# A change to a kernel

A Trainium2 kernel in Tile for eight cores. Each change is traced through the code before it is run; then its result is given, and at the end why.

## The inputs

From the reference program:

~~~python
D_MODEL = 1024
BATCH = 1
SEQ = 256
DEPTH = 2
D_MIX = D_MODEL
RG_WIDTH = D_MIX // 2
RG_BLOCKS = 8
RG_BLOCK = RG_WIDTH // RG_BLOCKS
CONV_W = 4
RG_C = 8.0
A_MIN = 0.9
A_MAX = 0.999
NSA_WIDTH = D_MIX - RG_WIDTH
HEAD_DIM = 64
N_HEADS = NSA_WIDTH // HEAD_DIM
N_KV = 2
HPG = N_HEADS // N_KV
KV_WIDTH = N_KV * HEAD_DIM
ROPE_DIM = HEAD_DIM // 4
ROPE_THETA = 500000.0
CMP_LEN = 32
CMP_STRIDE = 16
CMP_HIDDEN = 2 * HEAD_DIM
SEL_LEN = 64
SEL_TOPN = 16
WINDOW = 512
N_BRANCH = 3
Q_BLOCK = 128
EPS = 1e-6
NEG = -1e30
BIG = 1e30
N_IN = 2 * RG_WIDTH + 2 * NSA_WIDTH + 6 * KV_WIDTH + N_BRANCH * N_HEADS
kernel_name = "hybrid_rglru_nsa_parallel_heads"
_drawn_inputs = setup_float32
def setup_float32(seed: int = 0) -> dict:
    key = jax.random.key(0)
    ks = jax.random.split(key, 20)
    f32 = jnp.float32
    n = jax.random.normal
    a0 = jax.random.uniform(ks[10], (DEPTH, RG_WIDTH), f32, A_MIN, A_MAX)
    s0 = a0 ** (1.0 / RG_C)
    return {
        "x": n(ks[0], (BATCH, SEQ, D_MODEL), f32),
        "norm_g": 1.0 + 0.02 * n(ks[1], (DEPTH, D_MODEL), f32),
        "w_in": n(ks[2], (DEPTH, D_MODEL, N_IN), f32) * D_MODEL ** -0.5,
        "conv_w": n(ks[3], (DEPTH, CONV_W, RG_WIDTH), f32) * CONV_W ** -0.5,
        "conv_b": 0.01 * n(ks[4], (DEPTH, RG_WIDTH), f32),
        "rg_wr": n(ks[5], (DEPTH, RG_BLOCKS, RG_BLOCK, RG_BLOCK), f32) * RG_BLOCK ** -0.5,
        "rg_br": 0.01 * n(ks[6], (DEPTH, RG_WIDTH), f32),
        "rg_wi": n(ks[7], (DEPTH, RG_BLOCKS, RG_BLOCK, RG_BLOCK), f32) * RG_BLOCK ** -0.5,
        "rg_bi": 0.01 * n(ks[8], (DEPTH, RG_WIDTH), f32),
        "rg_lambda": jnp.log(s0) - jnp.log1p(-s0),
        "q_norm_g": 1.0 + 0.02 * n(ks[9], (DEPTH, HEAD_DIM), f32),
        "k_norm_g": 1.0 + 0.02 * n(ks[11], (DEPTH, N_BRANCH, HEAD_DIM), f32),
        "cmp_pe_k": 0.02 * n(ks[12], (DEPTH, CMP_LEN, HEAD_DIM), f32),
        "cmp_w1_k": n(ks[13], (DEPTH, CMP_LEN * HEAD_DIM, CMP_HIDDEN), f32) * (CMP_LEN * HEAD_DIM) ** -0.5,
        "cmp_w2_k": n(ks[14], (DEPTH, CMP_HIDDEN, HEAD_DIM), f32) * CMP_HIDDEN ** -0.5,
        "cmp_pe_v": 0.02 * n(ks[15], (DEPTH, CMP_LEN, HEAD_DIM), f32),
        "cmp_w1_v": n(ks[16], (DEPTH, CMP_LEN * HEAD_DIM, CMP_HIDDEN), f32) * (CMP_LEN * HEAD_DIM) ** -0.5,
        "cmp_w2_v": n(ks[17], (DEPTH, CMP_HIDDEN, HEAD_DIM), f32) * CMP_HIDDEN ** -0.5,
        "w_out": n(ks[18], (DEPTH, D_MIX, D_MODEL), f32) * D_MIX ** -0.5,
    }
def setup_float32(seed=0):
    import zlib
    import numpy as np
    out = dict(_drawn_inputs(seed))
    spreads = {}
    factors = {'norm_g': 5.013,
     'rg_br': 8.0,
     'rg_bi': 8.0,
     'q_norm_g': 8.0,
     'k_norm_g': 8.0,
     'cmp_pe_k': 8.0,
     'cmp_pe_v': 8.0,
     'conv_b': 2.727}
    for name, (base, spread) in spreads.items():
        noise = np.random.default_rng([zlib.crc32(name.encode()), seed]).standard_normal(out[name].shape)
        drawn = base * np.exp(spread * noise) if base else spread * noise
        out[name] = __import__('jax').numpy.asarray(drawn.astype(out[name].dtype))
    for name, factor in factors.items():
        out[name] = (out[name] * factor).astype(out[name].dtype)
    return out
def setup_inputs():
    return {k: jnp.asarray(v).astype(jnp.bfloat16) for k, v in setup_float32(0).items()}
~~~

## The kernel

This version passes the check below. Lines that stand in the diff are not repeated here, as marked.

~~~python
import numpy as np
import ml_dtypes
import concourse.bass as bass
from concourse import mybir
BF = mybir.dt.bfloat16
F32 = mybir.dt.float32
F32R = mybir.dt.float32r
AF = mybir.ActivationFunctionType
ALU = mybir.AluOpType
AX = mybir.AxisListType
G8 = [list(range(8))]
EPS = 1e-6
CLAMP = -43.0
def input_shard_spec():
    return {}
def _tables():
    pos = np.arange(256, dtype=np.float64)
    inv = 500000.0 ** (-np.arange(8, dtype=np.float64) / 8)
    ch = np.arange(128) % 64
    def cs(p):
        c = np.ones((128, len(p)))
        s = np.zeros((128, len(p)))
        for i in range(128):
            if ch[i] < 16:
                a = p * inv[ch[i] % 8]
                c[i], s[i] = np.cos(a), np.sin(a)
# ... lines 27 to 32 stand in the diff
            rot[m + 8, m] = -1.0
        elif ch[m] < 16:
            rot[m - 8, m] = 1.0
# ... lines 36 to 56 stand in the diff
    qtr = pid % 4
    from contextlib import ExitStack
    with ExitStack() as st:
        P = st.enter_context(tc.sbuf_pool(name="sb", bufs=1))
        PP = st.enter_context(tc.psum_pool(name="ps", bufs=8))
        cnt = [0]
        def sb(shape, dt, name):
            cnt[0] += 1
            return P.tile(shape, dt, name=f"{name}_{cnt[0]}")
        def ps(shape, name, dt=F32):
            cnt[0] += 1
# ... lines 68 to 144 stand in the diff
                sp.dma_start(out=wo[a * 64:(a + 1) * 64],
                             in_=ins["w_out"][l, a * 512:(a + 1) * 512, bass.ds(pid * 128, 128)].rearrange("(r p) n -> p r n", p=64))
            D["o"] = wo
# ... lines 148 to 174 stand in the diff
        sp8 = sb([64, 2], F32, "sp8")
# ... lines 176 to 228 stand in the diff
            act(ln_[:], ssq[:], AF.Ln, scale=1.0 / 1024, bias=epsb[:])
            act(rn[:], ln_[:], AF.Exp, scale=-0.5)
            ve.tensor_scalar(te[:], ssq[:], EPS / 1024, EPS * EPS, op0=ALU.mult, op1=ALU.add)
# ... lines 232 to 239 stand in the diff
                for xx in ((xh, xl) if two else (xh,)):
                    for k in range(8):
                        pe.matmul(pt, w(k), xx[:, k], start=(n == 0), stop=(n == tot - 1))
                        n += 1
            pc = ps([128, 256], "pc")
            proj(pc[:], lambda k: D["kc"][:, k], True)
# ... lines 246 to 264 stand in the diff
                for j in range(32):
                    if j < 16:
                        pe.matmul(ph[:, 0:16], D["w1"][:, j], src[:, 0:16, j], start=(n == 0), stop=(n == 63), skip_group_check=True)
                    else:
                        pe.matmul(ph[:, 1:17], D["w1"][:, j], src[:, 2:18, j - 16], start=False, stop=(n == 63), skip_group_check=True)
                    n += 1
            sqk = sb([128, 256], F32R, "sqk")
            act(sqk[:], pk[:], AF.Square)
            pm = ps([128, 256], "pm")
            pe.matmul(pm[:], blk_r, sqk[:], start=True, stop=False)
            pe.matmul(pm[:], one_r, dt_[:].rearrange("p a b -> p (a b)"), start=False, stop=True)
            lk = sb([128, 256], F32, "lk")
# ... lines 277 to 292 stand in the diff
            act(sqq[:], pq[0:64], AF.Square)
            pqm = ps([128, 2, 2], "pqm")
            for t in range(2):
                pe.matmul(pqm[:, t], sqq[:, t * 128:(t + 1) * 128], blk_r[0:64, 0:2], start=True, stop=True)
            rq = sb([128, 2], F32, "rq")
# ... lines 298 to 304 stand in the diff
            two_n = l == 0
            for t in range(2):
                pt = ps([128, 132], "pn")
                n = 0
                for xx in ((xh, xl) if two_n else (xh,)):
                    for k in range(8):
                        pe.matmul(pt[:, 0:131], xx[:, k, t * 128:(t + 1) * 128], D["n"][:, k, 0:131],
                                  start=(n == 0), stop=(n == (15 if two_n else 7)))
                        n += 1
                pn.append(pt)
            vv = sb([128, 2, 192], F32R, "vv")
            bg = sb([128, 2, 3], F32, "bg")
            for t in range(2):
                act(vv[:, t, 64:192], pn[t][:, 0:128], AF.Copy, scale=rn[:, t:t + 1])
                act(vv[:, t, 0:64], pn[t][:, 64:128], AF.Copy, scale=rn[:, t:t + 1])
                ve.tensor_scalar(bg[:, t], pn[t][:, 128:131], rn[:, t:t + 1], CLAMP, op0=ALU.mult, op1=ALU.max)
            def sigmoid(o, v, shape):
                e = sb(shape, F32, "sge")
                act(e[:], v, AF.Exp, scale=-1.0)
                act(e[:], e[:], AF.Ln, bias=1.0)
                act(o, e[:], AF.Exp, scale=-1.0)
            sg = sb([128, 2, 3], F32, "sg")
            sigmoid(sg[:], bg[:], [128, 2, 3])
            h0 = sb([64, 17], F32, "h0")
            ve.tensor_copy(h0[:], ph[:, 0:17])
            cst = sb([64, 1], F32, "cst")
            ve.tensor_tensor(cst[:], h0[:, 0:1], h0[:, 16:17], op=ALU.add)
            hz = sb([64, 16], F32, "hz")
            ve.tensor_scalar(hz[:], h0[:, 1:17], cst[:], None, op0=ALU.add)
            hc = sb([64, 16], F32, "hc")
            ve.tensor_scalar(hc[:], hz[:], CLAMP, None, op0=ALU.max)
            hg = sb([64, 16], F32, "hg")
            sigmoid(hg[:], hc[:], [64, 16])
            hs = sb([64, 16], F32, "hs")
            ve.tensor_tensor(hs[:], hz[:], hg[:], op=ALU.mult)
            hpay = sb([64, 2, 16], BF, "hpay")
            ve.tensor_copy(hpay[:, 0], hs[:])
            ve.tensor_tensor(hpay[:, 1], hs[:], hpay[:, 0], op=ALU.subtract)
            hall = sb([64, 8, 32], BF, "hall")
            with tc.collective(replica_groups=G8, shared_outs=[hall[:]], sems=1, stream=f"h{l}") as cc:
                (rs,) = cc.sems
                inc = cc.remote_dma_broadcast_einops(hall[:], hpay[:].rearrange("p a b -> p (a b)"), remote_sem=rs, repeat="R p f -> S p R f")
                cc.wait_inc(rs, inc, acquire=[hall[:]])
            Pt, ssum = [], sb([128, 2, 3], F32, "ssum")
            nb = sb([128, 2, 3], F32, "nb")
            for t in range(2):
                kk = 128 * (t + 1)
                s_ps = ps([128, 2, kk], "sps")
                for b, qt in enumerate((qs_t, qw_t)):
                    pe.matmul(s_ps[:, b], qt[:, t * 128:(t + 1) * 128], kh[:, 0:kk], start=True, stop=False)
                    pe.matmul(s_ps[:, b, t * 128:kk], ident_b, mask_b, start=False, stop=True)
                ve.tensor_reduce(nb[:, t, 0:2], s_ps[:], op=ALU.max, axis=AX.X, negate=True)
                ve.tensor_scalar(nb[:, t, 0:2], nb[:, t, 0:2], rq[:, t:t + 1], None, op0=ALU.mult)
                pr_ = sb([128, 2, kk], F32R, "P")
                for b in range(2):
                    act(pr_[:, b], s_ps[:, b], AF.Exp, scale=rq[:, t:t + 1], bias=nb[:, t, b:b + 1], accum_out=ssum[:, t, b:b + 1])
                Pt.append(pr_)
            pg = ps([128, 256], "pg")
            proj(pg[:], lambda k: D["g"][:, k], l == 0)
# ... lines 364 to 386 stand in the diff
            a2 = sb([64, 256], F32, "a2")
            act(a_[:], rs_[:, 0], AF.Exp, scale=sp8[:, l:l + 1])
            act(a2[:], rs_[:, 0], AF.Exp, scale=sp16[:, l:l + 1])
            ve.tensor_scalar(a2[:], a2[:], 0.99999994, None, op0=ALU.min)
# ... lines 391 to 403 stand in the diff
            pts = sb([128, 2, 2, 256], F32R, "pts")
            for t in range(2):
                ve.reciprocal(coef[:, t, 0:2], ssum[:, t, 0:2])
# ... lines 407 to 413 stand in the diff
                        pe.matmul(ptp[:, c, b], Pt[t][:, b, c * 128:(c + 1) * 128], dg[:, b], start=True, stop=True)
                for c in range(t + 1):
                    o_ = pts[:, c, :, t * 128:(t + 1) * 128]
                    if c == 0:
                        ve.tensor_copy(o_, ptp[:, c])
                    else:
                        act(o_, ptp[:, c], AF.Copy)
            hsel = sb([64, 4, 32], BF, "hsel")
            ve.tensor_copy(hsel[:], hall[:, bass.ds(grp * 4, 4)])
            pkc = ps([64, 16], "pkc")
            pvc = ps([16, 128], "pvc")
            n = 0
            for i in range(4):
                for a in range(2):
                    hh = hsel[:, i, a * 16:(a + 1) * 16]
                    pe.matmul(pkc[:], D["w2"][:, i, 0:64], hh, start=(n == 0), stop=(n == 7))
                    n += 1
            n = 0
            for i in range(4):
                for a in range(2):
                    hh = hsel[:, i, a * 16:(a + 1) * 16]
                    pe.matmul(pvc[:], hh, D["w2"][:, i], start=(n == 0), stop=(n == 7))
                    n += 1
            vc = sb([16, 128], F32R, "vc")
            act(vc[:], pvc[:], AF.Copy)
            sqc = sb([64, 16], F32R, "sqc")
            act(sqc[:], pkc[:], AF.Square)
            pcm = ps([64, 16], "pcm")
            pe.matmul(pcm[:], blk_r[0:64, 0:64], sqc[:], start=True, stop=True)
# ... lines 443 to 455 stand in the diff
                act(pc_[:], sc_ps[:], AF.Exp, scale=rq[:, t:t + 1], bias=nb[:, t, 2:3], accum_out=ssum[:, t, 2:3])
# ... lines 457 to 463 stand in the diff
            for t in range(2):
                py = ps([128, 128], "py")
                n = 0
                for c in range(t + 1):
                    for b in range(2):
                        lo = 0 if b == 0 else 64
                        pe.matmul(py[:], vv[:, c, lo:lo + 128], pts[:, c, b, t * 128:(t + 1) * 128], start=(n == 0), stop=False)
                        n += 1
                pe.matmul(py[:], vc[:], ptc_s[:, t], start=False, stop=True)
                ve.tensor_tensor(Y[64:128, t * 128:(t + 1) * 128], py[64:128], gs[64:128, t * 128:(t + 1) * 128], op=ALU.mult)
            Ya = sb([128, 8, 256], BF, "Ya")
            with tc.collective(replica_groups=G8, shared_outs=[Ya[:]], sems=1, stream=f"y{l}") as cc:
                (rs,) = cc.sems
                inc = cc.remote_dma_broadcast_einops(Ya[:], Y[:], remote_sem=rs, repeat="R p f -> S p R f")
                cc.wait_inc(rs, inc, acquire=[Ya[:]])
            if l == 0:
                po_ = ps([128, 256], "po")
                for t in range(2):
# ... lines 482 to 488 stand in the diff
                xha = sb([128, 8, 256], BF, "xha")
                with tc.collective(replica_groups=G8, shared_outs=[xha[:]], sems=1, stream="xh") as cc:
                    (rs,) = cc.sems
                    inc = cc.remote_dma_broadcast_einops(xha[:], xph[:], remote_sem=rs, repeat="R p f -> S p R f")
                    cc.wait_inc(rs, inc, acquire=[xha[:]])
                ve.scalar_tensor_tensor(xpl[:, 0:256], po_[:], g2, xph[:], op0=ALU.mult, op1=ALU.subtract)
                xsq = sb([128, 256], F32R, "xsq")
                act(xsq[:], po_[:], AF.Square)
                x2 = sb([128, 256], F32R, "x2")
                ve.tensor_copy(x2[:], po_[:])
                pss = ps([128, 2, 2], "pss")
                for t in range(2):
                    pe.matmul(pss[:, t], xsq[:, t * 128:(t + 1) * 128], one_r[:, 0:2], start=True, stop=True)
                ve.tensor_copy(xpl[:, 256:258], pss[:, :, 0])
                ve.tensor_tensor(xpl[:, 258:260], pss[:, :, 0], xpl[:, 256:258], op=ALU.subtract)
                xla = sb([128, 8, 260], BF, "xla")
                with tc.collective(replica_groups=G8, shared_outs=[xla[:]], sems=1, stream="xl") as cc:
                    (rs,) = cc.sems
                    inc = cc.remote_dma_broadcast_einops(xla[:], xpl[:], remote_sem=rs, repeat="R p f -> S p R f")
                    cc.wait_inc(rs, inc, acquire=[xla[:]])
                xh = xha
                xl = xla[:, :, 0:256]
                ssq = sb([128, 2], F32, "ssq2")
                ve.tensor_reduce(ssq[:], xla[:, :, 256:260].rearrange("p r (a t) -> p t r a", a=2), op=ALU.add, axis=AX.XY)
            else:
                fin = sb([128, 2, 128], BF, "fin")
                fa = sb([128, 2, 8, 128], BF, "fa")
                for t in range(2):
                    pf = ps([128, 128], "pf")
                    pe.matmul(pf[:], x2[:, t * 128:(t + 1) * 128], id_r, start=True, stop=False)
                    for r in range(8):
                        pe.matmul(pf[:], Ya[:, r, t * 128:(t + 1) * 128], D["o"][:, r], start=False, stop=(r == 7))
                    act(fin[:, t], pf[:], AF.Copy)
                with tc.collective(replica_groups=G8, shared_outs=[fa[:]], sems=1, stream="f") as cc:
                    (rs,) = cc.sems
                    inc = cc.remote_dma_broadcast_einops(fa[:], fin[:], remote_sem=rs, repeat="R p t f -> S p t R f")
                    cc.wait_inc(rs, inc, acquire=[fa[:]])
                sp.dma_start(out=out[0].rearrange("(t p) n -> p t n", p=128), in_=fa[:].rearrange("p t r f -> p t (r f)"))
~~~

## The check

Each version is built for the chip and then run in the instruction-level simulator with its race detector on. The run must end, and the outputs must be finite and agree with the reference within bounds. A version can fail by a data race, a semaphore race, a deadlock, NaN or inf, wrong values, a read of memory that it has not written, or a refusal by the build. The simulator fills memory that was never written with NaN and refuses most reads of bytes that still belong to an earlier tile. Tile gives a tile its slot at its first write; tiles of one tag take their slots in the order in which the code first writes them, while other ready work may be reordered; a deadlock over slots is found when the kernel is built. The race detector takes semaphore waits and drains, with what follows from them, as order. Queue order serves between TensorE's matmuls and transposes, except in the row-tile case below; on another engine it does not order a compute instruction's write after an earlier compute instruction's read, whatever the distance. It also counts as data races, when nothing orders them, two engines on one PSUM bank and 32-partition quadrant, reads included; two matmuls from different row tiles of one tiling mode into one bank and quadrant; and two Pool instructions in which different Q7 cores both read or both write the same 16 partitions, the cores being counted from each operand's start partition. A wait on an engine's compute instruction covers its earlier compute instructions. Most reads of SBUF or PSUM bytes last written under another tensor's name are refused, padding included.

## Change 1, to the kernel above

~~~diff
--- before.py
+++ after.py
@@ -27,6 +27,7 @@
         return c, s
     C, S = cs(pos)
     Cc, Sc = cs(np.arange(16) * 16.0 + 31.0)
+    f = np.concatenate([C, Cc, S, Sc], axis=1)[:16].astype(np.float32)
     rot = np.zeros((128, 128))
     for m in range(128):
         if ch[m] < 8:
@@ -36,21 +37,19 @@
     ident = np.eye(128)
     blk = np.kron(np.eye(2), np.ones((64, 64))) / 64.0
     ones = np.ones((128, 128))
-    f = np.concatenate([C, S, Cc, Sc, rot, ident, blk, ones], axis=1).astype(np.float32)
     mask = np.where(np.arange(128)[None, :] <= np.arange(128)[:, None], 0.0, -1e30)
     t = np.arange(256)
     ce = np.arange(16) * 16 + 31
     cm = np.where(((ce[None, :] <= t[:, None]) | (t[:, None] < 31)) & (np.arange(16)[None, :] < 15), 0.0, -1e30)
-    b = np.concatenate([ident, mask, cm[:128], cm[128:]], axis=1).astype(ml_dtypes.bfloat16)
-    valid = (t >= 31).astype(np.float32).reshape(2, 128).T.copy()
-    return f, b, valid
+    b = np.concatenate([ident, rot, ident, blk, ones, mask, cm[:128], cm[128:],
+                        (t >= 31).astype(float).reshape(2, 128).T], axis=1).astype(ml_dtypes.bfloat16)
+    return f, b
 def kernel(tc, ins, outs):
     nc = tc.nc
     out = outs[0]
-    f_np, b_np, valid_np = _tables()
+    f_np, b_np = _tables()
     f_dr = nc.inline_tensor(f_np, name="tabf")
     b_dr = nc.inline_tensor(b_np, name="tabb")
-    v_dr = nc.inline_tensor(valid_np, name="tabv")
     sp, po, ve, sc, pe = nc.sync, nc.gpsimd, nc.vector, nc.scalar, nc.tensor
     pid = nc.partition_id()
     grp = pid // 4
@@ -68,77 +67,75 @@
             return PP.tile(shape, dt, name=f"{name}_{cnt[0]}", tag="ps")
         act = sc.activation
         sc.preload_act_table_set("natural_log_exp_and_others")
+        def wsrc(l, lo, n):
+            return ins["w_in"][l, :, bass.ds(lo, n)].rearrange("(k p) n -> p k n", p=128)
         x_nat = sb([128, 2, 1024], BF, "xnat")
+        tb = sb([128, 802], BF, "tb")
+        rows = sb([48, 128], BF, "rows")
+        cs_t = sb([128, 544], F32, "cs")
+        po.memset(rows[:], 0.0)
+        po.memset(cs_t[:, 0:272], 1.0)
+        po.memset(cs_t[:, 272:544], 0.0)
+        sc.dma_start(out=tb[:, 0:128], in_=b_dr[:, 0:128])
         for t in range(2):
             sp.dma_start(out=x_nat[:, t], in_=ins["x"][0, t * 128:(t + 1) * 128])
-        tb = sb([128, 288], BF, "tb")
-        sc.dma_start(out=tb[:], in_=b_dr[:, :])
-        ident_b, mask_b = tb[:, 0:128], tb[:, 128:256]
-        rows = sb([48, 128], BF, "rows")
-        ve.memset(rows[:], 0.0)
-        po.dma_start(out=rows[0:16], in_=ins["norm_g"].rearrange("l (k p) -> (l k) p", p=128))
-        po.dma_start(out=rows[16:18, 0:64], in_=ins["q_norm_g"][:, :])
-        po.dma_start(out=rows[16:18, 64:128], in_=ins["q_norm_g"][:, :])
-        po.dma_start(out=rows[18:20], in_=ins["k_norm_g"][:, 1:3].rearrange("l a c -> l (a c)"))
-        po.dma_start(out=rows[20:22, 0:64], in_=ins["k_norm_g"][:, 0])
-        po.dma_start(out=rows[22:30, 0:64], in_=ins["conv_w"][:, :, bass.ds(pid * 64, 64)].rearrange("l k c -> (l k) c"))
-        for i, n in enumerate(["conv_b", "rg_br", "rg_bi", "rg_lambda"]):
-            po.dma_start(out=rows[30 + 2 * i:32 + 2 * i, 0:64], in_=ins[n][:, bass.ds(pid * 64, 64)])
-        po.dma_start(out=rows[38:39], in_=ins["norm_g"][1:2, bass.ds(pid * 128, 128)])
-        def wload(l, lo, n, name, eng=sp):
-            w = sb([128, 8, n], BF, name)
-            eng.dma_start(out=w[:], in_=ins["w_in"][l, :, bass.ds(lo, n)].rearrange("(k p) n -> p k n", p=128))
-            return w
-        def kvload(l, base, step, name, eng=sp):
-            w = sb([128, 8, 128], BF, name)
-            for a in range(2):
-                eng.dma_start(
-                    out=w[:, :, a * 64:(a + 1) * 64],
-                    in_=ins["w_in"][l, :, bass.ds(base + a * step + grp * 64, 64)].rearrange("(k p) n -> p k n", p=128))
-            return w
-        W = []
-        tf = sb([128, 1056], F32, "tf")
+        sc.dma_start(out=rows[0:16], in_=ins["norm_g"].rearrange("l (k p) -> (l k) p", p=128))
+        for a in range(2):
+            sc.dma_start(out=rows[16:18, a * 64:a * 64 + 64], in_=ins["q_norm_g"][:, :])
+        sc.dma_start(out=rows[18:20], in_=ins["k_norm_g"][:, 1:3].rearrange("l a c -> l (a c)"))
+        sc.dma_start(out=rows[20:22, 0:64], in_=ins["k_norm_g"][:, 0])
         wr_b = sb([64, 2, 2, 64], BF, "wrb")
         pe_rows = sb([64, 128], BF, "perows")
-        valid = sb([128, 2], F32, "valid")
         xown = sb([128, 2, 128], BF, "xown")
+        rows2 = sb([32, 128], BF, "rows2")
+        po.memset(rows2[:], 0.0)
+        W = []
         for l in range(2):
             D = {}
-            D["kc"] = kvload(l, 1536, 128, "wkc")
-            if l == 0:
-                sc.dma_start(out=tf[:], in_=f_dr[:, :])
-            D["k"] = kvload(l, 1792, 256, "wk")
-            D["q"] = wload(l, pid * 64 + 1024, 64, "wq")
+            def pair(name, lo0, lo1, w=None):
+                if w is None:
+                    w = sb([128, 8, 128], BF, name)
+                for a, lo in enumerate((lo0, lo1)):
+                    sp.dma_start(out=w[:, :, a * 64:(a + 1) * 64], in_=wsrc(l, lo, 64))
+                return w
             w1 = sb([128, 32, 64], BF, "w1bd")
             po.memset(w1[0:64, :, 32:64], 0.0)
             po.memset(w1[64:128, :, 0:32], 0.0)
+            w2 = sb([64, 4, 128], BF, "w2")
+            po.memset(w2[:], 0.0)
+            D["kc"] = pair("wkc", grp * 64 + 1536, grp * 64 + 1664)
+            if l == 0:
+                sp.dma_start(out=pe_rows[:, 0:64], in_=ins["cmp_pe_k"].rearrange("l j c -> (l j) c"))
+                sp.dma_start(out=pe_rows[:, 64:128], in_=ins["cmp_pe_v"].rearrange("l j c -> (l j) c"))
             for a, n in enumerate(["cmp_w1_k", "cmp_w1_v"]):
                 sp.dma_start(out=w1[a * 64:(a + 1) * 64, :, a * 32:(a + 1) * 32],
                              in_=ins[n][l, :, bass.ds(qtr * 32, 32)].rearrange("(j c) h -> c j h", c=64))
             D["w1"] = w1
             if l == 0:
-                po.dma_start(out=pe_rows[:, 0:64], in_=ins["cmp_pe_k"].rearrange("l j c -> (l j) c"))
-                po.dma_start(out=pe_rows[:, 64:128], in_=ins["cmp_pe_v"].rearrange("l j c -> (l j) c"))
+                sp.dma_start(out=tb[:, 128:802], in_=b_dr[:, 128:802])
+                for a in range(2):
+                    sp.dma_start(out=cs_t[a * 64:a * 64 + 16], in_=f_dr[:, :])
+            D["k"] = pair("wk", grp * 64 + 1792, grp * 64 + 2048)
+            wq = sb([128, 8, 64], BF, "wq")
+            sp.dma_start(out=wq[:], in_=wsrc(l, pid * 64 + 1024, 64))
+            D["q"] = wq
+            wx = sb([128, 8, 64], BF, "wx")
+            sp.dma_start(out=wx[:], in_=wsrc(l, pid * 64, 64))
+            D["x"] = wx
+            if l == 0:
+                sp.dma_start(out=rows2[0:8, 0:64], in_=ins["conv_w"][:, :, bass.ds(pid * 64, 64)].rearrange("l k c -> (l k) c"))
+                for i, n in enumerate(["conv_b", "rg_br", "rg_bi", "rg_lambda"]):
+                    sp.dma_start(out=rows2[8 + 2 * i:10 + 2 * i, 0:64], in_=ins[n][:, bass.ds(pid * 64, 64)])
+                sp.dma_start(out=rows2[16:17], in_=ins["norm_g"][1:2, bass.ds(pid * 128, 128)])
                 for a, n in enumerate(["rg_wr", "rg_wi"]):
-                    po.dma_start(out=wr_b[:, :, a], in_=ins[n][:, bass.ds(pid, 1)].rearrange("l o c d -> c (l o) d"))
-                po.dma_start(out=valid[:], in_=v_dr[:, :])
-            D["x"] = wload(l, pid * 64, 64, "wx")
+                    sp.dma_start(out=wr_b[:, :, a], in_=ins[n][:, bass.ds(pid, 1)].rearrange("l o c d -> c (l o) d"))
             wn = sb([128, 8, 132], BF, "wn")
-            for a in range(2):
-                sp.dma_start(out=wn[:, :, a * 64:(a + 1) * 64],
-                             in_=ins["w_in"][l, :, bass.ds(1920 + a * 256 + grp * 64, 64)].rearrange("(k p) n -> p k n", p=128))
-            sp.dma_start(out=wn[:, :, 128:131],
-                         in_=ins["w_in"][l, :, bass.ds(pid * 3 + 2816, 3)].rearrange("(k p) n -> p k n", p=128))
+            pair("wn", grp * 64 + 1920, grp * 64 + 2176, w=wn)
+            sp.dma_start(out=wn[:, :, 128:131], in_=wsrc(l, pid * 3 + 2816, 3))
             D["n"] = wn
-            wg = sb([128, 8, 128], BF, "wg")
-            for a in range(2):
-                sp.dma_start(out=wg[:, :, a * 64:(a + 1) * 64],
-                             in_=ins["w_in"][l, :, bass.ds(pid * 64 + (512 if a == 0 else 2304), 64)].rearrange("(k p) n -> p k n", p=128))
-            D["g"] = wg
-            w2 = sb([64, 4, 128], BF, "w2")
-            po.memset(w2[:], 0.0)
-            po.dma_start(out=w2[0:32, :, 0:64], in_=ins["cmp_w2_k"][l].rearrange("(r p) c -> p r c", p=32))
-            po.dma_start(out=w2[32:64, :, 64:128], in_=ins["cmp_w2_v"][l].rearrange("(r p) c -> p r c", p=32))
+            D["g"] = pair("wg", pid * 64 + 512, pid * 64 + 2304)
+            sp.dma_start(out=w2[0:32, :, 0:64], in_=ins["cmp_w2_k"][l].rearrange("(r p) c -> p r c", p=32))
+            sp.dma_start(out=w2[32:64, :, 64:128], in_=ins["cmp_w2_v"][l].rearrange("(r p) c -> p r c", p=32))
             D["w2"] = w2
             wo = sb([128, 8, 128], BF, "wo")
             for a in range(2):
@@ -148,27 +145,57 @@
             if l == 0:
                 sp.dma_start(out=xown[:], in_=ins["x"][0, :, bass.ds(pid * 128, 128)].rearrange("(t p) d -> p t d", p=128))
             W.append(D)
-        C, S = tf[:, 0:256], tf[:, 256:512]
-        Cc, Sc = tf[:, 512:528], tf[:, 528:544]
-        ident = tf[:, 672:800]
-        cr = sb([128, 512], F32R, "cr")
-        ve.tensor_copy(cr[:], tf[:, 544:1056])
-        rot_r, id_r, blk_r, one_r = cr[:, 0:128], cr[:, 128:256], cr[:, 256:384], cr[:, 384:512]
+        C, Cc, S, Sc = cs_t[:, 0:256], cs_t[:, 256:272], cs_t[:, 272:528], cs_t[:, 528:544]
+        ident_b, mask_b, cm_b = tb[:, 0:128], tb[:, 640:768], tb[:, 768:800]
         epsb = sb([128, 1], F32, "epsb")
         ve.memset(epsb[:], EPS)
-        wr_r = sb([64, 2, 2, 64], F32R, "wrr")
-        ve.tensor_copy(wr_r[:], wr_b[:])
+        ident = sb([128, 128], F32, "ident")
+        ve.tensor_copy(ident[:], ident_b)
         rp = ps([128, 48], "rp", BF)
         pe.transpose(rp[:], rows[:], ident_b[0:48, 0:48])
         cols = sb([128, 48], F32, "cols")
         ve.tensor_copy(cols[:], rp[:])
+        xh = sb([128, 8, 256], BF, "xh")
+        xl = sb([128, 8, 256], BF, "xl")
+        ssq = sb([128, 2], F32, "ssq")
+        junk = sb([128, 1024], BF, "junk")
+        for k in range(8):
+            xp = ps([128, 256], "xp", BF)
+            for t in range(2):
+                pe.transpose(xp[:, t * 128:(t + 1) * 128], x_nat[:, t, k * 128:(k + 1) * 128], ident_b)
+            g = cols[:, k:k + 1]
+            act(xh[:, k], xp[:], AF.Copy, scale=g)
+            ve.scalar_tensor_tensor(xl[:, k], xp[:], g, xh[:, k], op0=ALU.mult, op1=ALU.subtract)
+        for t in range(2):
+            act(junk[:], x_nat[:, t], AF.Square, accum_out=ssq[:, t:t + 1])
+        cr = sb([128, 512], F32R, "cr")
+        ve.tensor_copy(cr[:], tb[:, 128:640])
+        rot_r, id_r, blk_r, one_r = cr[:, 0:128], cr[:, 128:256], cr[:, 256:384], cr[:, 384:512]
+        valid = sb([128, 2], F32, "valid")
+        ve.tensor_copy(valid[:], tb[:, 800:802])
         pp_ = ps([128, 64], "pp", BF)
         pe.transpose(pp_[:], pe_rows[:], ident_b[0:64, 0:64])
+        CH = []
+        for l in range(2):
+            ch = sb([128, 18, 16], BF, "chi")
+            cl = sb([128, 18, 16], BF, "clo")
+            po.memset(cl[:, 0], 0.0)
+            po.memset(cl[:, 17], 0.0)
+            ve.tensor_copy(ch[:, 0], pp_[:, 32 * l:32 * l + 16])
+            ve.tensor_copy(ch[:, 17], pp_[:, 32 * l + 16:32 * l + 32])
+            CH.append((ch, cl))
+        rp2 = ps([128, 32], "rp2", BF)
+        pe.transpose(rp2[:], rows2[:], ident_b[0:32, 0:32])
+        cols2 = sb([128, 32], F32, "cols2")
+        ve.tensor_copy(cols2[:], rp2[:])
+        wr_r = sb([64, 2, 2, 64], F32R, "wrr")
+        ve.tensor_copy(wr_r[:], wr_b[:])
+        lam = cols2[0:64, 14:16]
         nab = sb([64, 2], F32, "nab")
         sp1 = sb([64, 2], F32, "sp1")
-        ve.tensor_scalar(sp1[:], cols[0:64, 36:38], -1.0, 0.0, op0=ALU.mult, op1=ALU.max)
-        ve.tensor_scalar(nab[:], cols[0:64, 36:38], -1.0, None, op0=ALU.mult)
-        ve.tensor_tensor(nab[:], nab[:], cols[0:64, 36:38], op=ALU.min)
+        ve.tensor_scalar(sp1[:], lam, -1.0, 0.0, op0=ALU.mult, op1=ALU.max)
+        ve.tensor_scalar(nab[:], lam, -1.0, None, op0=ALU.mult)
+        ve.tensor_tensor(nab[:], nab[:], lam, op=ALU.min)
         act(nab[:], nab[:], AF.Exp)
         act(nab[:], nab[:], AF.Ln, bias=1.0)
         ve.tensor_tensor(sp1[:], sp1[:], nab[:], op=ALU.add)
@@ -176,53 +203,39 @@
         sp16 = sb([64, 2], F32, "sp16")
         ve.tensor_scalar(sp8[:], sp1[:], -8.0, None, op0=ALU.mult)
         ve.tensor_scalar(sp16[:], sp1[:], -16.0, None, op0=ALU.mult)
-        K = []
-        for l in range(2):
+        qs_t = sb([128, 256], F32R, "qs")
+        qw_t = sb([128, 256], F32R, "qw")
+        kc_t = sb([128, 16], F32R, "kct")
+        zx_t = sb([64, 260], F32R, "zx")
+        Z0 = sb([128, 256], F32, "Z0")
+        ve.memset(Z0[:], 0.0)
+        ve.tensor_copy(qs_t[64:128], Z0[64:128])
+        ve.tensor_copy(qw_t[0:64], Z0[0:64])
+        ve.tensor_copy(kc_t[:], Z0[:, 0:16])
+        ve.tensor_copy(zx_t[:, 0:4], Z0[0:64, 0:4])
+        def consts(l):
             T = {}
             gq = sb([128, 1], F32, "gq")
             ve.tensor_scalar(gq[:], cols[:, 16 + l:17 + l], 0.125, None, op0=ALU.mult)
-            T["qC"], T["qS"], T["kC"], T["kS"] = (sb([128, 256], F32, n) for n in ("qC", "qS", "kC", "kS"))
-            po.tensor_scalar(T["qC"][:], C, gq[:], None, op0=ALU.mult)
-            po.tensor_scalar(T["qS"][:], S, gq[:], None, op0=ALU.mult)
-            po.tensor_scalar(T["kC"][:], C, cols[:, 18 + l:19 + l], None, op0=ALU.mult)
-            po.tensor_scalar(T["kS"][:], S, cols[:, 18 + l:19 + l], None, op0=ALU.mult)
-            T["cC"], T["cS"] = (sb([64, 16], F32, n) for n in ("cC", "cS"))
-            po.tensor_scalar(T["cC"][:], Cc[0:64], cols[0:64, 20 + l:21 + l], None, op0=ALU.mult)
-            po.tensor_scalar(T["cS"][:], Sc[0:64], cols[0:64, 20 + l:21 + l], None, op0=ALU.mult)
+            T["qI"], T["qR"], T["kI"], T["kR"] = (sb([128, 128], F32R, n) for n in ("qI", "qR", "kI", "kR"))
+            gk = cols[:, 18 + l:19 + l]
+            act(T["kI"][:], ident[:], AF.Copy, scale=gk)
+            ve.tensor_scalar(T["kR"][:], tb[:, 128:256], gk, None, op0=ALU.mult)
+            act(T["qI"][:], ident[:], AF.Copy, scale=gq[:])
+            ve.tensor_scalar(T["qR"][:], tb[:, 128:256], gq[:], None, op0=ALU.mult)
             cd = sb([64, 4, 64], F32R, "cd")
             for k in range(4):
-                po.tensor_scalar(cd[:, k], ident[0:64, 0:64], cols[0:64, 22 + 4 * l + k:23 + 4 * l + k], None, op0=ALU.mult)
+                ve.tensor_scalar(cd[:, k], ident_b[0:64, 0:64], cols2[0:64, 4 * l + k:1 + 4 * l + k], None, op0=ALU.mult)
             T["cd"] = cd
-            ch = sb([128, 18, 16], BF, "chi")
-            cl = sb([128, 18, 16], BF, "clo")
-            po.memset(cl[:, 0], 0.0)
-            po.memset(cl[:, 17], 0.0)
-            ve.tensor_copy(ch[:, 0], pp_[:, 32 * l:32 * l + 16])
-            ve.tensor_copy(ch[:, 17], pp_[:, 32 * l + 16:32 * l + 32])
-            T["ch"], T["cl"] = ch, cl
-            K.append(T)
-        qs_t = sb([128, 256], F32R, "qs")
-        qw_t = sb([128, 256], F32R, "qw")
-        kc_t = sb([128, 16], F32R, "kct")
-        ve.tensor_scalar(qs_t[64:128], C[64:128], 0.0, None, op0=ALU.mult)
-        ve.tensor_scalar(qw_t[0:64], C[0:64], 0.0, None, op0=ALU.mult)
-        ve.tensor_scalar(kc_t[:], C[:, 0:16], 0.0, None, op0=ALU.mult)
-        xh = sb([128, 8, 256], BF, "xh")
-        xl = sb([128, 8, 256], BF, "xl")
-        ssq = sb([128, 2], F32, "ssq")
-        junk = sb([128, 1024], BF, "junk")
-        for k in range(8):
-            xp = ps([128, 256], "xp", BF)
-            for t in range(2):
-                pe.transpose(xp[:, t * 128:(t + 1) * 128], x_nat[:, t, k * 128:(k + 1) * 128], ident_b)
-            g = cols[:, k:k + 1]
-            act(xh[:, k], xp[:], AF.Copy, scale=g)
-            ve.scalar_tensor_tensor(xl[:, k], xp[:], g, xh[:, k], op0=ALU.mult, op1=ALU.subtract)
-        for t in range(2):
-            act(junk[:], x_nat[:, t], AF.Square, accum_out=ssq[:, t:t + 1])
+            T["cI"], T["cR"] = (sb([64, 64], F32R, n) for n in ("cI", "cR"))
+            gc = cols[0:64, 20 + l:21 + l]
+            ve.tensor_scalar(T["cI"][:], ident_b[0:64, 0:64], gc, None, op0=ALU.mult)
+            ve.tensor_scalar(T["cR"][:], tb[0:64, 128:192], gc, None, op0=ALU.mult)
+            T["ch"], T["cl"] = CH[l]
+            return T
         x2 = None
         for l in range(2):
-            D, T = W[l], K[l]
+            D, T = W[l], consts(l)
             rn = sb([128, 2], F32, "rn")
             te = sb([128, 2], F32, "te")
             ln_ = sb([128, 2], F32, "ln")
@@ -232,8 +245,8 @@
             dr = sb([128, 2, 128], F32R, "dr")
             dt_ = sb([128, 2, 128], F32R, "dt")
             for t in range(2):
-                ve.tensor_scalar(dr[:, t], ident, rn[:, t:t + 1], None, op0=ALU.mult)
-                po.tensor_scalar(dt_[:, t], ident, te[:, t:t + 1], None, op0=ALU.mult)
+                ve.tensor_scalar(dr[:, t], ident[:], rn[:, t:t + 1], None, op0=ALU.mult)
+                act(dt_[:, t], ident[:], AF.Copy, scale=te[:, t:t + 1])
             def proj(pt, w, two):
                 n = 0
                 tot = 16 if two else 8
@@ -246,19 +259,16 @@
             rb = ps([128, 256], "rb")
             pe.matmul(rb[:], one_r, dr[:].rearrange("p a b -> p (a b)"), start=True, stop=True)
             rstd = sb([128, 256], F32, "rstd")
-            ve.tensor_copy(rstd[:], rb[:])
+            act(rstd[:], rb[:], AF.Copy)
             c32 = sb([128, 256], F32, "c32")
             ve.tensor_tensor(c32[:], pc[:], rstd[:], op=ALU.mult)
             chs, cls = T["ch"][:, 1:17].rearrange("p a b -> p (a b)"), T["cl"][:, 1:17].rearrange("p a b -> p (a b)")
-            po.tensor_copy(chs, c32[:])
-            po.tensor_tensor(cls, c32[:], chs, op=ALU.subtract)
+            act(chs, c32[:], AF.Copy)
+            ve.tensor_tensor(cls, c32[:], chs, op=ALU.subtract)
             pk = ps([128, 256], "pk")
             proj(pk[:], lambda k: D["k"][:, k], True)
-            wq2 = sb([128, 8, 2, 64], BF, "wq2")
-            for a in range(2):
-                po.tensor_copy(wq2[:, :, a], D["q"][:])
             pq = ps([128, 256], "pq")
-            proj(pq[:], lambda k: wq2[:, k].rearrange("p a b -> p (a b)"), True)
+            proj(pq[:], lambda k: D["q"][:, k].unsqueeze(1).broadcast_to([128, 2, 64]), True)
             ph = ps([64, 32], "ph")
             n = 0
             for src in (T["ch"], T["cl"]):
@@ -277,16 +287,16 @@
             rk = sb([128, 256], F32, "rk")
             act(lk[:], pm[:], AF.Ln)
             act(rk[:], lk[:], AF.Exp, scale=-0.5)
-            def rope(pz, c, s, prt, n):
+            def rope(pz, c, s, I_, R_, prt, n):
                 t1 = sb([prt, n], F32R, "t1")
                 t2 = sb([prt, n], F32R, "t2")
                 ve.tensor_tensor(t1[:], pz, c, op=ALU.mult)
                 ve.tensor_tensor(t2[:], pz, s, op=ALU.mult)
                 pr = ps([prt, n], "pr")
-                pe.matmul(pr[:], id_r[0:prt, 0:prt], t1[:], start=True, stop=False)
-                pe.matmul(pr[:], rot_r[0:prt, 0:prt], t2[:], start=False, stop=True)
+                pe.matmul(pr[:], I_[:], t1[:], start=True, stop=False)
+                pe.matmul(pr[:], R_[:], t2[:], start=False, stop=True)
                 return pr
-            pkr = rope(pk[:], T["kC"][:], T["kS"][:], 128, 256)
+            pkr = rope(pk[:], C, S, T["kI"], T["kR"], 128, 256)
             kh = sb([128, 256], F32R, "kh")
             ve.tensor_tensor(kh[:], pkr[:], rk[:], op=ALU.mult)
             sqq = sb([64, 256], F32R, "sqq")
@@ -298,7 +308,7 @@
             ve.tensor_tensor(rq[:], pqm[:, :, 0], te[:], op=ALU.add)
             act(rq[:], rq[:], AF.Ln)
             act(rq[:], rq[:], AF.Exp, scale=-0.5)
-            pqr = rope(pq[:], T["qC"][:], T["qS"][:], 128, 256)
+            pqr = rope(pq[:], C, S, T["qI"], T["qR"], 128, 256)
             act(qs_t[0:64], pqr[0:64], AF.Copy)
             act(qw_t[64:128], pqr[64:128], AF.Copy)
             pn = []
@@ -364,23 +374,22 @@
             gt = sb([128, 256], F32, "gt")
             ve.tensor_tensor(gt[:], pg[:], rstd[:], op=ALU.mult)
             gc = sb([128, 256], F32, "gc")
-            po.tensor_scalar(gc[:], gt[:], CLAMP, None, op0=ALU.max)
+            ve.tensor_scalar(gc[:], gt[:], CLAMP, None, op0=ALU.max)
             gs = sb([128, 256], F32, "gs")
             px = ps([64, 256], "px")
             proj(px[:], lambda k: D["x"][:, k], l == 0)
-            zx = sb([64, 260], F32R, "zx")
-            ve.tensor_scalar(zx[:, 0:4], C[0:64, 0:4], 0.0, None, op0=ALU.mult)
+            zx = zx_t
             ve.tensor_tensor(zx[:, 4:260], px[:], rstd[0:64], op=ALU.mult)
             pcv = ps([64, 256], "pcv")
             for k in range(4):
                 pe.matmul(pcv[:], T["cd"][:, k], zx[:, k + 1:k + 257], start=(k == 0), stop=(k == 3))
             xc = sb([64, 256], F32R, "xc")
-            act(xc[:], pcv[:], AF.Identity, bias=cols[0:64, 30 + l:31 + l])
+            act(xc[:], pcv[:], AF.Identity, bias=cols2[0:64, 8 + l:9 + l])
             pri = ps([64, 2, 256], "pri")
             ri = sb([64, 2, 256], F32, "ri")
             for a in range(2):
                 pe.matmul(pri[:, a], wr_r[:, l, a], xc[:], start=True, stop=True)
-                ve.tensor_scalar(ri[:, a], pri[:, a], cols[0:64, 32 + 2 * a + l:33 + 2 * a + l], CLAMP, op0=ALU.add, op1=ALU.max)
+                ve.tensor_scalar(ri[:, a], pri[:, a], cols2[0:64, 10 + 2 * a + l:11 + 2 * a + l], CLAMP, op0=ALU.add, op1=ALU.max)
             rs_ = sb([64, 2, 256], F32, "rs")
             sigmoid(rs_[:], ri[:], [64, 2, 256])
             a_ = sb([64, 256], F32, "a")
@@ -391,13 +400,13 @@
             act(a2[:], a2[:], AF.Ln, scale=-1.0, bias=1.0)
             act(a2[:], a2[:], AF.Exp, scale=0.5)
             gx = sb([64, 256], F32, "gx")
-            po.tensor_tensor(gx[:], rs_[:, 1], xc[:].bitcast(F32), op=ALU.mult)
+            ve.tensor_tensor(gx[:], rs_[:, 1], xc[:].bitcast(F32), op=ALU.mult)
             u = sb([64, 256], F32, "u")
             ve.tensor_tensor(u[:], a2[:], gx[:], op=ALU.mult)
             h = sb([64, 256], F32, "h")
             ve.tensor_tensor_scan(h[:], a_[:], u[:], 0.0, op0=ALU.mult, op1=ALU.add)
             sigmoid(gs[:], gc[:], [128, 256])
-            po.tensor_tensor(gs[:], gs[:], gt[:], op=ALU.mult)
+            ve.tensor_tensor(gs[:], gs[:], gt[:], op=ALU.mult)
             Y = sb([128, 256], BF, "Y")
             ve.tensor_tensor(Y[0:64], h[:], gs[0:64], op=ALU.mult)
             coef = sb([128, 2, 3], F32, "coef")
@@ -407,7 +416,10 @@
                 ve.tensor_tensor(coef[:, t, 0:2], coef[:, t, 0:2], sg[:, t, 1:3], op=ALU.mult)
                 dg = sb([128, 2, 128], F32R, "dg")
                 for b in range(2):
-                    (ve if b == 0 else po).tensor_scalar(dg[:, b], ident, coef[:, t, b:b + 1], None, op0=ALU.mult)
+                    if b == 0:
+                        ve.tensor_scalar(dg[:, b], ident[:], coef[:, t, b:b + 1], None, op0=ALU.mult)
+                    else:
+                        act(dg[:, b], ident[:], AF.Copy, scale=coef[:, t, b:b + 1])
                 ptp = ps([128, t + 1, 2, 128], "ptp")
                 for c in range(t + 1):
                     for b in range(2):
@@ -443,13 +455,13 @@
             rkc = sb([64, 16], F32, "rkc")
             act(rkc[:], pcm[:], AF.Ln, bias=epsb[0:64])
             act(rkc[:], rkc[:], AF.Exp, scale=-0.5)
-            pcr = rope(pkc[:], T["cC"][:], T["cS"][:], 64, 16)
+            pcr = rope(pkc[:], Cc[0:64], Sc[0:64], T["cI"], T["cR"], 64, 16)
             ve.tensor_tensor(kc_t[0:64], pcr[:], rkc[:], op=ALU.mult)
             ptc_s = sb([16, 2, 128], F32R, "ptc")
             for t in range(2):
                 sc_ps = ps([128, 16], "scp")
                 pe.matmul(sc_ps[:], qs_t[:, t * 128:(t + 1) * 128], kc_t[:], start=True, stop=False)
-                pe.matmul(sc_ps[:], ident_b, tb[:, 256 + 16 * t:272 + 16 * t], start=False, stop=True)
+                pe.matmul(sc_ps[:], ident_b, cm_b[:, 16 * t:16 * t + 16], start=False, stop=True)
                 ve.tensor_reduce(nb[:, t, 2:3], sc_ps[:], op=ALU.max, axis=AX.X, negate=True)
                 ve.tensor_scalar(nb[:, t, 2:3], nb[:, t, 2:3], rq[:, t:t + 1], None, op0=ALU.mult)
                 pc_ = sb([128, 16], F32R, "Pc")
@@ -457,7 +469,7 @@
                 ve.reciprocal(coef[:, t, 2:3], ssum[:, t, 2:3])
                 ve.tensor_scalar(coef[:, t, 2:3], coef[:, t, 2:3], sg[:, t, 0:1], valid[:, t:t + 1], op0=ALU.mult, op1=ALU.mult)
                 dgc = sb([128, 128], F32R, "dgc")
-                ve.tensor_scalar(dgc[:], ident, coef[:, t, 2:3], None, op0=ALU.mult)
+                ve.tensor_scalar(dgc[:], ident[:], coef[:, t, 2:3], None, op0=ALU.mult)
                 ptc = ps([16, 128], "ptcp")
                 pe.matmul(ptc[:], pc_[:], dgc[:], start=True, stop=True)
                 ve.tensor_copy(ptc_s[:, t], ptc[:])
@@ -482,7 +494,7 @@
                     pe.matmul(po_[:, t * 128:(t + 1) * 128], xown[:, t], ident_b, start=(t == 0), stop=False, skip_group_check=True)
                 for r in range(8):
                     pe.matmul(po_[:], D["o"][:, r], Ya[:, r], start=False, stop=(r == 7), skip_group_check=True)
-                g2 = cols[:, 38:39]
+                g2 = cols2[:, 16:17]
                 xph = sb([128, 256], BF, "xph")
                 xpl = sb([128, 260], BF, "xpl")
                 act(xph[:], po_[:], AF.Copy, scale=g2)
~~~

### Trace

1. Hunks, in order.
 - `_tables`: `f` becomes `[C, Cc, S, Sc]` cut to 16 rows; rot, ident, blk, ones and valid move into bf16 `b`; `valid` and `tabv` go.
 - Loads: `tb` [128,802], `cs_t` [128,544], `rows` cut down, new `rows2` [32,128]; all gpsimd DMAs move to sync or scalar; `wsrc`/`pair` replace `wload`/`kvload`.
 - Prologue: `ident` F32 tile, x transposes before `pp_`, `CH`, new PSUM tile `rp2` (tag "ps"), `cols2`, `Z0`, `zx_t`.
 - `consts(l)`: `qI,qR,kI,kR,cI,cR` instead of `qC…cS`.
 - Layer body: several Pool ops move to vector or scalar; `wq2` goes and a broadcast stationary operand replaces it; `rope` takes matrices; `zx` becomes one tile for both layers; biases come from `cols2`, masks from `cm_b`, `g2` from column 16.

2. Table columns. `b` is 128·6 = 768 (ident 0, rot 128, ident 256, blk 384, ones 512, mask 640), cm at 768 and 784, valid at 800 and 801: 802 in all, the tile's width. Readers: `cr` takes `tb[:, 128:640]`, whose quarters are rot, id, blk, one, as the names on `cr` say. `mask_b` is 640:768, `cm_b[:, 16*t:16*t+16]` gives 768:784 and 784:800, `valid` 800:802. In bf16, 1/64, ±1, 0 and 1 are exact. Could the transposed valid array turn the concatenation's layout? The other pieces are row-major and mixed inputs give a row-major result. Layout agrees.

3. `f` is 256+16+256+16 = 544 columns, and the slices 0:256, 256:272, 272:528, 528:544 match. Does dropping rows 16 and up lose values? `ch = np.arange(128) % 64`, and only `ch[i] < 16` changes c from 1 and s from 0. `po.memset(cs_t[:, 0:272], 1.0)` and the zero memset cover all 128 partitions; the DMA fills 0–15 (a=0) and 64–79 (a=1), which share `ch`. The DMAs follow overlapping memsets, so Tile puts a wait between them. Every byte is written before `C`, `S` are read.

4. Rows. `rows`: 0–15 norm_g, 16–17 q, 18–19 k, 20–21 compressed k; readers use `k`, `16 + l`, `18 + l`, `20 + l`. Row 20–21 columns 64:128 are memset zero, and `gc` reads only partitions 0:64. `rows2`: conv_w at 0–7, read as `4 * l + k`; conv_b 8–9, read as `8 + l`; br 10–11, bi 12–13, read as `10 + 2 * a + l` (l=1,a=1 gives 13); lambda 14–15 is `lam`; norm 16 is `g2`. Rows 17–31 are zero from the memset, so the transpose reads no NaN. Output count 32 is even, as the Trainium skill's PSUM page wants of 2-byte transposes.

5. Weight offsets, old against new: kc 1536 and 1536+128 = 1664; k 1792 and 2048; n 1920 and 2176; g 512 and 2304; q, x, gates unchanged. `pair(..., w=wn)` fills 0:128, the next DMA 128:131, and matmuls read `0:131`. `w2` is memset before its two DMAs, `w1` likewise on its off-diagonal blocks. No cast occurs: every load is bf16 to bf16 or F32 to F32, so leaving the gpsimd queue is legal; the Trainium skill's DMA page reserves only casts and accumulates for SWDGE.

6. `rope`. Old: t1[p] = z·C·g[p], then identity and rotation. New: t1[p] = z·C, and `kI[p,m] = ident[p,m]·gk[p]`. A matmul sums over p of lhsT[p,m]·t1[p], so the gain sits on the contracted partition p in both forms; the same holds for `kR` from `tb[:, 128:256]`. A gain applied on the output index would have been wrong for the rotation; it is not that. `qR` uses `gq`, a bf16 gain times 0.125, exact. For the compressed keys, `tb[0:64, 128:192]` is rot[0:64, 0:64], `Cc[0:64]` is [64,16]; `prt`, n = 64, 16 fit. Both operands of each matmul are F32R.

7. Broadcast q weights. `D["q"][:, k].unsqueeze(1).broadcast_to([128, 2, 64])` gives steps [row,128],[0,2],[1,64]: 128 columns, w[0..63] twice, what `wq2` held. Is it legal as stationary operand? The partition step stays in dim 0, and the Trainium skill's SBUF page gives an operand step/count pairs after that; a zero step remains inside the row. The skill does not say how a stationary operand with two free dims is checked by the builder. Output `pq[:]` is [128,256], M=128. No line refutes it; it stays a residual doubt.

8. Shared `zx_t`. Columns 0:4 are zeroed once by `ve.tensor_copy(zx_t[:, 0:4], Z0[0:64, 0:4])`; layers write only `zx[:, 4:260]`. Conv reads k+1…k+256, for k=0 1:257, for k=3 4:260: all written. Layer 1's write follows layer 0's conv reads on TensorE; Tile tracks this as a write after read on one tile and adds the semaphore. `kc_t` [64:128] stays zero from Z0 while [0:64] is rewritten; `qs_t[64:128]` and `qw_t[0:64]` come from Z0, the other halves from `pqr`. Nothing goes unwritten.

9. PSUM slots, 8 of tag "ps". First writes: rp 0, xp 1–7 then xp 0 (after `cols` read rp), pp_ 1, rp2 2, pc 3, rb 4, pk 5, pq 6, ph 7, pm 0, and so on. Could `pp_` hold a slot too long? Its readers are now all four `ch` copies in the `CH` loop, before layer 0, so it is released on DMA data alone. rp2 waits for `rows2` DMAs on sync; those wait for a Pool memset. Those DMAs need no PSUM slot, so no cycle. In a layer the order pc, rb, pk, pq, ph, pm, pr, pqm, pr, pn, pn, sps is unmoved, and the readers that release each keep their dependencies: `rstd` merely changes engine. pc frees after `c32`, which needs `rb`, already in a slot.

10. Engine moves. `act(rstd[:], rb[:], AF.Copy)` reads rb's bank and vector reads pc's bank: two slots, two banks. `act(chs, c32[:], ...)` then `ve.tensor_tensor(cls, c32[:], chs)` is a cross-engine chain that Tile orders. `act(dg[:, 1], ident[:], AF.Copy, scale=coef...)` waits on the vector write of `coef`. Copy with a [P,1] scale already serves `xh`, and is legal for ScalarE. The new two-input vector ops start at one partition: `gs`/`gt` at 0, `nab`/`lam` at 0, `gx` at 0, so no quadrant mismatch.

11. Pool memsets. `w1[64:128]` starts at partition 64, so cores count from there, while `cs_t` and `cl` count from 0. Do two touch the same bytes? `rows`, `cs_t` halves, `rows2`, `w1` halves, `w2`, `cl[:, 0]`, `cl[:, 17]` are disjoint addresses, so no pair meets. Pool reads nothing now.

12. Space. Removed per partition: `tf` 4224, eight 1024-byte rope tables, two `wq2` of 2048. Added: `cs_t` 2176, more `tb` 1028, eight 512-byte matrices, `ident`, `Z0`. Usage falls.

13. Weighing. No race, missing write or wrong index was found; gains, columns and offsets agree. The riskiest new access is the zero-step stationary read of `D["q"]`, whose content is closed by `broadcast_to([128, 2, 64])` against the old `wq2` halves and whose acceptance by the build is the remaining risk. Next is `zx_t` across layers, closed by `zx[:, 4:260]`. The forecast is that it passes.

Verdict before the run: it passes the check (chance of passing: 87 in 100).

### Result

The version was refused by the build.

~~~text
AssertionError: matmul: the stationary operand (lhsT) lowers to [[512, 128], [0, 2], [1, 64]], which must be a [K, M] pattern with exactly one free dimension (got 3 dims including the partition dim); slice or rearrange lhsT so its free dims merge (the compiler back end: "RHS AP can only have one free dimension")
~~~

## Trying a fix

The build allows a stationary operand one free dimension. The refused pattern `[[512, 128], [0, 2], [1, 64]]` is `D["q"][:, k].unsqueeze(1).broadcast_to([128, 2, 64])`: 512 is the row of `wq`, 8 * 64 elements, and the zero step repeats 64 columns twice. Steps 0 and 1 cannot merge. Step 7 held this open as a doubt only. The change set it off by dropping `wq2`, whose two halves merged into 128 adjacent columns. A repair can store both copies side by side. Loading them with `pair`, given the same offset twice, does so without restoring Pool copies; `D["q"][:, k]` is then `[[1024, 128], [1, 128]]`. The other printed stationary operands have one free dimension.

~~~diff
--- before.py
+++ after.py
@@ -117,7 +117,5 @@
                     sp.dma_start(out=cs_t[a * 64:a * 64 + 16], in_=f_dr[:, :])
             D["k"] = pair("wk", grp * 64 + 1792, grp * 64 + 2048)
-            wq = sb([128, 8, 64], BF, "wq")
-            sp.dma_start(out=wq[:], in_=wsrc(l, pid * 64 + 1024, 64))
-            D["q"] = wq
+            D["q"] = pair("wq", pid * 64 + 1024, pid * 64 + 1024)
             wx = sb([128, 8, 64], BF, "wx")
             sp.dma_start(out=wx[:], in_=wsrc(l, pid * 64, 64))
@@ -269,5 +267,5 @@
             proj(pk[:], lambda k: D["k"][:, k], True)
             pq = ps([128, 256], "pq")
-            proj(pq[:], lambda k: D["q"][:, k].unsqueeze(1).broadcast_to([128, 2, 64]), True)
+            proj(pq[:], lambda k: D["q"][:, k], True)
             ph = ps([64, 32], "ph")
             n = 0
~~~

Each `wq` now holds the 128 columns that `wq2` held, for 1024 more bytes per partition and layer, so the refusal should go. A hidden fault likely remains: Pool has lost its DMAs and their waits, and `po.memset(w1[64:128], ...)` gives partitions 64 to 127 to cores 0 to 3, while the memsets of `cs_t` and `cl` give them to cores 4 to 7. Disjoint bytes do not excuse that pair, so a race report is the likelier result. Chance of passing: 14 in 100.

The patched version passed the check.

The run confirms that `pair` with one offset twice removes the refusal; the patched version was not run on a chip. The patch cures the fault. It gives up the single 64-column `wq` load: sync now loads the same columns twice per layer, into 1024 more bytes per partition. The forecast's "so a race report is the likelier result" was false: the race detector accepted the Pool memsets as they stand.

## Why change 1 failed

The rule that decides the case comes from the message: the free dimensions of a matmul's stationary operand must merge into one. Two of them with nonzero steps merge when the outer step equals the inner step times the inner count.

Before the change, `wq2[:, k].rearrange("p a b -> p (a b)")` met this, because its halves were stored next to each other.

On a chip. The build refuses this version, so no program exists and nothing reaches a chip.

The trace in hindsight. Step 7 reached the exact line and asked the right question, then left it open: "No line refutes it; it stays a residual doubt." It let the step/count pairs of the SBUF page stand for a stationary operand and gave the shape as 128 columns without asking whether the two free dims merge. The printed code hinted at the rule: the kernel stored `wq2` by two copies and then flattened it, work that a zero-step view would have made needless. Every other printed stationary operand, such as `D["w1"][:, j]` or `T["cd"][:, k]`, has one free dim. Step 13 named this the riskiest access and still forecast a pass.

The rest of the trace's forecast held: with this operand mended, the patched version passed.

Step 11 tested the Pool memsets for shared bytes, while the check's rule asks whether different cores write the same 16 partitions. Its "so no pair meets" therefore did not follow, though the run reported no race.

Step 12 listed "eight 512-byte matrices" but left out small tiles such as `cI`, `cR`, `rows2` and `cols2`; its conclusion that usage falls is unaffected.

To carry over. When a stored, flattened copy of a matmul's stationary operand is replaced by a broadcast view, write out its step/count pairs and check that the free dims merge into one; a zero step before a unit-step dim of 64 does not.
